# A change to a kernel

A Trainium2 kernel in Tile. Each change is traced through the code before it is run; then its result is given, and at the end why.

## The inputs

From the reference program:

~~~python
D_MODEL = 1024
BATCH = 1
SEQ = 512
DEPTH = 1
N_META = 16
CHUNK = 128
ROPE_BASE = 10000.0
EPS = 1e-6
MLA_HEADS = 8
MLA_Q_LORA = 384
MLA_KV_LORA = 256
MLA_NOPE = 64
MLA_ROPE = 32
MLA_V = 64
MLA_QK = MLA_NOPE + MLA_ROPE
RET_HEADS = 8
RET_DK = 64
RET_DV = 128
PEER_HEADS = 8
PEER_NKEYS = 128
PEER_EXPERTS = PEER_NKEYS * PEER_NKEYS
PEER_DQ = 128
PEER_TOPK = 16
PEER_BLOCK = 256
IN_SIZES = (MLA_Q_LORA, MLA_KV_LORA, MLA_ROPE, RET_HEADS * RET_DK, RET_HEADS * RET_DK,
            RET_HEADS * RET_DV, RET_HEADS * RET_DV, D_MODEL, D_MODEL)
IN_WIDTH = sum(IN_SIZES)
POOL_WINDOWS = (2, 4, 8, 16)
POOL_GROUPS = len(POOL_WINDOWS)
POOL_WIDTH = D_MODEL // 2
POOL_GW = POOL_WIDTH // POOL_GROUPS
N_HEADS = 16
HEAD_DIM = 64
N_KV_GROUPS = 2
HPG = N_HEADS // N_KV_GROUPS
NSA_WIDTH = N_HEADS * HEAD_DIM
KV_WIDTH = N_KV_GROUPS * HEAD_DIM
CMP_LEN = 32
CMP_STRIDE = 16
CMP_HIDDEN = 256
SEL_BLOCK = 64
N_SEL = 16
WINDOW = 512
Q_BLOCK = 64
SEL_BONUS = 1e4
NEG_INF = -1e30
def setup_inputs(seed=0):
    out = dict(first_inputs(seed))
    for name, value in second_inputs(seed + 1).items():
        if name != "x":
            out[name + "_2"] = value
    return out
def setup_inputs(seed=0):
    import zlib
    import numpy as np
    out = dict(_drawn_inputs(seed))
    spreads = {}
    factors = {'g_q_lora': 7.112,
     'g_kv_lora': 6.195,
     'g_qk_q': 7.521,
     'g_qk_k': 6.839,
     'g_ret_gn': 24.659,
     'pe_k_2': 57.013,
     'pe_v_2': 36.078,
     'g_ffn': 7.332,
     'norm_mix_2': 7.263,
     'pool_scale_2': 4.249,
     'w_ck1_2': 5.246,
     'w_ck2_2': 5.031,
     'norm_mlp_2': 3.056}
    for name, (base, spread) in spreads.items():
        noise = np.random.default_rng([zlib.crc32(name.encode()), seed]).standard_normal(out[name].shape)
        drawn = base * np.exp(spread * noise) if base else spread * noise
        out[name] = __import__('jax').numpy.asarray(drawn.astype(out[name].dtype))
    for name, factor in factors.items():
        out[name] = (out[name] * factor).astype(out[name].dtype)
    return out
~~~

## The kernel

This version passes the check below. Parts that the changes do not touch are left out, as marked.

~~~python
import math
from contextlib import ExitStack
import numpy as np
import concourse.bass as bass
import concourse.tile as tile
from concourse import mybir
F32 = mybir.dt.float32
F32R = mybir.dt.float32r
U32 = mybir.dt.uint32
I32 = mybir.dt.int32
AF = mybir.ActivationFunctionType
OP = mybir.AluOpType
AX = mybir.AxisListType
P = 128
T = 512
M = 16
L = T + M
NT = T // P
D = 1024
KD = D // P
EPS = 1e-6
NEG = -1e30
GT = 3
TD = 3 * P
TB = 16
NTB = TD // TB
SLOT = 8 * L
def _chunks(w, width):
    k, n = w.shape
    a = w.reshape(k // P, P, n // width, width).transpose(2, 1, 0, 3)
    return np.ascontiguousarray(a).reshape(n // width, P, (k // P) * width)
def _cols(v):
    return np.ascontiguousarray(np.asarray(v).reshape(-1, P).T)
def _rope_tab(pos, half, base=10000.0):
    inv = (np.float32(base) ** (-np.arange(half, dtype=np.float32) / np.float32(half))).astype(np.float32)
    ang = pos.astype(np.float32)[:, None] * inv[None, :]
    return np.cos(ang).astype(np.float32), np.sin(ang).astype(np.float32)
def _constants():
    f = np.float32
    ident = np.eye(P, dtype=f)
# ... lines 41 to 76 left out
C_ID, C_MASK, C_TRI, C_IOTA, C_INV, C_ONE, C_CMP = 0, 128, 640, 768, 896, 960, 964
R_MLA, R_NSA, R_CMP = 0, 320, 832
def _layout(i):
# ... lines 80 to 103 left out
    a["v_rows"] = np.ascontiguousarray(i["peer_v"][0])
    a["gcol"] = np.ascontiguousarray(np.concatenate([
        _cols(i["g_mix"][0]), _cols(i["g_q_lora"][0]), _cols(i["g_kv_lora"][0]), _cols(i["g_ffn"][0]),
        _cols(i["norm_mix_2"][0]), _cols(i["norm_mlp_2"][0]), _cols(i["norm_final_2"]),
# ... lines 108 to 117 left out
    a["w_pool"] = np.ascontiguousarray(i["w_pool_2"][0].transpose(1, 0, 2)).reshape(P, 512)
    pe = np.stack([i["pe_k_2"][0], i["pe_v_2"][0]], 0)
    pe = pe.transpose(2, 0, 1).reshape(64, 64)
    a["pe"] = np.ascontiguousarray(np.concatenate([pe, pe], 0))
# ... lines 122 to 132 left out
    a["w_f2"] = np.concatenate([_chunks(f2[b * 1024:(b + 1) * 1024], 256) for b in range(4)], 0)
    return a
G_MIX, G_QL, G_KVL, G_FFN, G_MIX2, G_MLP2, G_FIN, G_POOL = 0, 8, 11, 13, 21, 29, 37, 45
def build(tc, A, OUT, tap=None):
    nc = tc.nc
    es = ExitStack()
    V, S, G, TE = nc.vector, nc.scalar, nc.gpsimd, nc.tensor
    if tap is None:
        tap = lambda *a: None
    def pool(name, bufs=1, stack=es, **kw):
        return stack.enter_context(tc.tile_pool(name=name, bufs=bufs, **kw))
    cp = pool("cst")
    dp = pool("dram", space=bass.MemoryType.DRAM)
    banks = {}
    def psum(tag, n, stack):
        banks[tag] = (pool("psum" + tag, stack=stack, space=bass.MemoryType.PSUM, reuse_waits="tile"), n)
    def bank(tag, name):
        p, n = banks[tag]
        return p.tile([P, 512], F32, name=name, tag=tag, bufs=n)
    def mmps(name="mm"):
        return bank("mm", name)
    def tpps(name="tp"):
        return bank("tp", name)
    cst = cp.tile([P, 964 + NT * 64], F32, name="cstt")
    nc.sync.dma_start(cst, A["cst"])
    gcol = cp.tile([P, 49], F32, name="gcolt")
    nc.sync.dma_start(gcol, A["gcol"])
    rope = cp.tile([P, 960], F32, name="ropet")
    nc.sync.dma_start(rope, A["rope"])
    eps = cp.tile([P, 1], F32, name="epst")
    V.memset(eps, EPS)
    ident = cst[:, C_ID:C_ID + P]
    iota = cst[:, C_IOTA:C_IOTA + P]
    ones = cst[:, C_ONE:C_ONE + 1]
    flip = [0]
    def split(src, hi, lo, lo_eng=None):
        S.copy(hi, src)
        (lo_eng or V).tensor_tensor(lo, src, hi.bitcast(F32), op=OP.subtract)
    wts = {}
    def weight_pool(stack, words=2048, tag="w", bufs=2):
        wts[tag] = (pool("wts" + tag, stack=stack), words, bufs)
    def weights(ap, n, lo_pool=3, tag="w"):
        wp, words, bufs = wts[tag]
        raw = wp.tile([P, words], F32, name=tag + "r", bufs=bufs)
        nc.sync.dma_start(raw[:, :n], ap)
        hi = wp.tile([P, words], F32R, name=tag + "h", bufs=2)
        lo = wp.tile([P, words], F32R, name=tag + "l", bufs=2)
        flip[0] += 1
        if isinstance(lo_pool, int):
            lo_pool = V if flip[0] % lo_pool else G
        split(raw[:, :n], hi[:, :n], lo[:, :n], lo_pool)
        return hi, lo
    def kview(pair, kt, width):
        return tuple(t[:, :kt * width].rearrange("p (k c) -> p k c", k=kt) for t in pair)
    def mm3(out, l, r, first, last):
        (lh, ll), (rh, rl) = l, r
        TE.matmul(out, lh, rh, start=first, stop=False)
        TE.matmul(out, lh, rl, start=False, stop=False)
        TE.matmul(out, ll, rh, start=False, stop=last)
    def fm(out, w, act, c0, t0, n, kt=KD):
        for k in range(kt):
            mm3(out, (w[0][:, k, c0:c0 + P], w[1][:, k, c0:c0 + P]),
                (act[0][k][:, t0:t0 + n], act[1][k][:, t0:t0 + n]), k == 0, k == kt - 1)
    def tm(out, w, act, c0, n, t0, m, kt=KD):
        for k in range(kt):
            mm3(out, (act[0][k][:, t0:t0 + m], act[1][k][:, t0:t0 + m]),
                (w[0][:, k, c0:c0 + n], w[1][:, k, c0:c0 + n]), k == 0, k == kt - 1)
    def toks(n):
        return [(t, t * P, min(P, n - t * P)) for t in range((n + P - 1) // P)]
    def rstd_cols(sqs, n, width, out):
        ps = tpps(name="ssq")
        for t, t0, m in toks(n):
            for k, s in enumerate(sqs):
                TE.matmul(ps[:m, t:t + 1], s[:, t0:t0 + m], ones, start=k == 0, stop=k == len(sqs) - 1)
        for a, b, m in ((0, NT, P),) + (((NT, NT + 1, M),) if n > T else ()):
            S.activation(out[:m, a:b], ps[:m, a:b], AF.Sqrt, scale=1.0 / width, bias=eps[:m])
            V.reciprocal(out[:m, a:b], out[:m, a:b])
    def ks(t):
        return [t[:, k] for k in range(t.shape[1])]
    def norm_fm(src, n, g0, put, sq, xn, row):
        for k in range(KD):
            S.activation(sq[:, k, :n], src[:, k, :n], AF.Square)
        col = cp.tile([P, 8], F32, name="ncol", bufs=2)
        rstd_cols(ks(sq), n, D, col)
        ps = tpps(name="nb")
        for t, t0, m in toks(T):
            TE.matmul(ps[:, t0:t0 + m], col[:m, t:t + 1].to_broadcast([m, P]), ident, start=True, stop=True)
        S.copy(row[:, :T], ps)
        if n > T:
            ps = tpps(name="nb")
            TE.matmul(ps[:, :M], col[:M, NT:NT + 1].to_broadcast([M, P]), ident[:M, :M], start=True, stop=True)
            S.copy(row[:, T:n], ps[:, :M])
        for k in range(KD):
            V.scalar_tensor_tensor(xn[:, k, :n], src[:, k, :n], gcol[:, g0 + k:g0 + k + 1], row[:, :n],
                                   op0=OP.mult, op1=OP.mult)
            put(k, xn[:, k, :n])
    def put_split(hi, lo):
        def f(k, x):
            split(x, hi[k], lo[k], G if k % 3 == 2 else V)
        return f
    def rope_op(dst, src, c, sn, sp, shape, tp, add=None):
        m, h, w = shape
        hf = w // 2
        a = tp.tile([P, 256], F32, name="ropea", bufs=2)
        b = tp.tile([P, 256], F32, name="ropeb", bufs=2)
        a = a[:m, :h * w].rearrange("p (h d) -> p h d", h=h)
        b = b[:m, :h * w].rearrange("p (h d) -> p h d", h=h)
        if len(c) == 1:
            V.tensor_tensor(a, src, c[0], op=OP.mult)
        else:
            V.tensor_tensor(a[:, :, :hf], src[:, :, :hf], c[0], op=OP.mult)
            V.tensor_tensor(a[:, :, hf:], src[:, :, hf:], c[1], op=OP.mult)
        V.tensor_tensor(b[:, :, :hf], src[:, :, hf:], sn, op=OP.mult)
        V.tensor_tensor(b[:, :, hf:], src[:, :, :hf], sp, op=OP.mult)
        (add or G).tensor_tensor(dst, a, b, op=OP.add)
    def rope_tab(off, w, m, h):
        hf = w // 2
        c = rope[:m, off:off + w][:, None, :].to_broadcast([m, h, w])
        sn = rope[:m, off + w:off + w + hf][:, None, :].to_broadcast([m, h, hf])
        sp = rope[:m, off + w + hf:off + 2 * w][:, None, :].to_broadcast([m, h, hf])
        return (c,), sn, sp
    def big(pool_, name, dt=F32, words=SLOT):
        return pool_.tile([P, words], dt, name=name, tag="s")
    def two(tp, name="t2", dt=F32):
        return tp.tile([P, L], dt, name=name, tag="t2")
    h1 = cp.tile([P, KD, L], F32, name="h1")
    st = ExitStack()
    psum("mm", 6, st)
    psum("tp", 2, st)
    weight_pool(st)
    sp_ = pool("slots", bufs=6, stack=st)
    t2 = pool("mtwo", bufs=10, stack=st)
    tp = pool("mtmp", stack=st)
    tap("norm1")
    src = A["hT"].rearrange("p (k t) -> p k t", k=KD)
    for k in range(0, KD, 2):
        nc.sync.dma_start(h1[:, k:k + 2], src[:, k:k + 2])
    hn = tuple(ks(big(sp_, n, F32R).rearrange("p (k t) -> p k t", k=KD)) for n in ("hnh", "hnl"))
    gqk = tp.tile([P, 192], F32, name="gqkt")
    nc.sync.dma_start(gqk, A["gqk"].to_broadcast([P, 192]))
    norm_fm(h1, L, G_MIX, put_split(*hn), big(sp_, "sq").rearrange("p (k t) -> p k t", k=KD),
            big(sp_, "xn").rearrange("p (k t) -> p k t", k=KD), two(t2))
    tap("latent")
    def latent(t, wname, kt, g0, n, cols, pieces, rst):
        c = tuple(t[:, j * kt * n:(j + 1) * kt * n].rearrange("p (k t) -> p k t", k=kt) for j in range(2))
        sqs = []
        for k in range(kt):
            if k * P % cols == 0:
                w = kview(weights(A[wname][k * P // cols], KD * cols), KD, cols)
            s = two(t2)
            for a, b in pieces:
                ps = mmps()
                fm(ps[:, :b - a], w, hn, k * P % cols, a, b - a)
                g = gcol[:, g0 + k:g0 + k + 1]
                S.activation(c[0][:, k, a:b], ps[:, :b - a], AF.Copy, scale=g)
                V.scalar_tensor_tensor(c[1][:, k, a:b], ps[:, :b - a], g, c[0][:, k, a:b].bitcast(F32),
                                       op0=OP.mult, op1=OP.subtract)
                S.activation(s[:, a:b], ps[:, :b - a], AF.Square)
            sqs.append(s)
        rstd_cols(sqs, n, kt * P, rst)
        return tuple(map(ks, c))
    rq = tp.tile([P, 8], F32, name="rq")
    rkv = tp.tile([P, 8], F32, name="rkv")
    cq = latent(big(sp_, "cq", F32R), "w_cq", 3, G_QL, T, 128, ((0, T),), rq)
    ckv = latent(big(sp_, "ckv", F32R), "w_ckv", 2, G_KVL, L, 256, ((0, L // 2), (L // 2, L)), rkv)
    wk = two(t2)
    nc.sync.dma_start(wk[:, :KD * 32], A["w_kpe"][0])
    wkh, wkl = two(t2, "wkh", F32R), two(t2, "wkl", F32R)
    split(wk[:, :KD * 32], wkh[:, :KD * 32], wkl[:, :KD * 32])
    wkp = kview((wkh, wkl), KD, 32)
    kpe = tp.tile([P, 5, 32], F32, name="kpe")
    ssp = tp.tile([P, 8], F32, name="ssp")
    for t, t0, m in toks(L):
        ps = tpps(name="kpp")
        tm(ps[:m, :32], wkp, hn, 0, 32, t0, m)
        x = tp.tile([P, 2, 32], F32, name="kpx", bufs=2)
        S.activation(x[:m, 0], ps[:m, :32], AF.Square, accum_out=ssp[:m, t:t + 1])
        V.tensor_tensor(x[:m, 1], ps[:m, :32], gqk[:m, 160:192], op=OP.mult)
        rope_op(kpe[:m, t:t + 1], x[:m, 1:2], *rope_tab(R_MLA + 64 * t, 32, m, 1), (m, 1, 32), tp)
    tap("mlaq")
    qT = big(sp_, "qT").rearrange("p (h t) -> p h t", h=8)
    kT = big(sp_, "kT").rearrange("p (h t) -> p h t", h=8)
    ssq = tp.tile([P, NT, 8], F32, name="ssqq")
    for c in range(2):
        w = kview(weights(A["w_uq"][c], 3 * 384), 3, 384)
        for t, t0, m in toks(T):
# ... lines 319 to 321 left out
            s = two(t2)
            S.activation(s[:, :384], ps[:, :384], AF.Square)
            V.tensor_reduce(ssq[:, t, 4 * c:4 * c + 4], s[:, :384].rearrange("p (h d) -> p h d", h=4),
                            axis=AX.X, op=OP.add)
            q = two(t2)[:, :384].rearrange("p (h d) -> p h d", h=4)
            V.tensor_tensor(q[:, :, :64], pq[:, :, :64], gqk[:, None, :64].to_broadcast([P, 4, 64]), op=OP.mult)
            x = tp.tile([P, 4, 32], F32, name="qx", bufs=2)
# ... lines 329 to 334 left out
    sc = tp.tile([P, NT, 8], F32, name="scq")
    r2 = tp.tile([P, NT], F32, name="r2")
    V.tensor_tensor(r2, rq[:, :NT], rq[:, :NT], op=OP.mult)
    V.tensor_tensor(sc, ssq, r2[:, :, None].to_broadcast([P, NT, 8]), op=OP.mult)
    S.activation(sc, sc, AF.Sqrt, scale=1.0 / 96, bias=eps)
# ... lines 340 to 346 left out
    for t, t0, m in toks(L):
        for c in range(2):
# ... lines 349 to 357 left out
            rk = tp.tile([P, 4], F32, name="rk", bufs=2)[:m]
# ... lines 359 to 381 left out
    for i, t0, _ in toks(T):
        n = (i + 1) * P
        mx = tp.tile([P, 5, 8], F32, name="mx", bufs=2)
# ... lines 385 to 387 left out
        sm = tp.tile([P, 8, M], F32, name="sm", bufs=2)
# ... lines 389 to 416 left out
        pmt = tp.tile([P, P], F32, name="pmt", bufs=2)
        V.tensor_copy(pmt, pt[:, :P])
        TE.matmul(po, pmt, vm, start=False, stop=True, skip_group_check=True)
# ... lines 420 to 450 left out
        for t, t0, m in toks(L):
# ... lines 452 to 457 left out
    wst = tp.tile([P, 4, P], F32, name="wst")
    def state_add(k_, v_, m, first):
        for j in range(4):
            ps = tpps(name="kvp")
            TE.matmul(ps[:, :256], k_[:m, j * P:(j + 1) * P], v_(j)[:m], start=True, stop=True)
            for s in range(2):
                a, b = wst[s * 64:(s + 1) * 64, j], ps[s * 64:(s + 1) * 64, s * P:(s + 1) * P]
                if first:
                    V.tensor_copy(a, b)
                else:
                    V.tensor_tensor(a, b, a, op=OP.add)
    state_add(rkm, lambda j: rvm[j // 2][:, (j % 2) * 256:(j % 2 + 1) * 256], M, True)
    for t, t0, _ in toks(T):
# ... lines 471 to 478 left out
        for b in range(2):
            r = slice(b * 64, b * 64 + 64)
            ps = mmps()
            for j in range(4):
                TE.matmul(ps[:, j * P:(j + 1) * P], xT[1][r, j], xT[0][r, j], start=True, stop=True)
            sT = two(t2)[:, :512].rearrange("p (h c) -> p h c", h=4)
            V.tensor_tensor(sT, ps.rearrange("p (h c) -> p h c", h=4),
                            cst[:, None, C_TRI:C_TRI + P].to_broadcast([P, 4, P]), op=OP.mult)
            py = mmps()
            for j in range(4):
                o = py[:, j * P:(j + 1) * P]
                TE.matmul(o, sT[:, j], rv[:, t, (2 * j + b) * P:(2 * j + b + 1) * P], start=True, stop=False)
                TE.matmul(o, xT[0][r, j], wst[r, j], start=False, stop=True)
            st6 = tp.tile([P, 4, 6], F32, name="st6", bufs=2)
            mv = tp.tile([P, 4, 2], F32, name="mv", bufs=2)
# ... lines 494 to 496 left out
            rs = tp.tile([P, 4], F32, name="rs", bufs=2)
# ... lines 498 to 500 left out
            for j in range(4):
                V.tensor_scalar(y[:, t, (2 * j + b) * P:(2 * j + b + 1) * P], py[:, j * P:(j + 1) * P],
                                mv[:, j, 0:1], rs[:, j:j + 1], op0=OP.subtract, op1=OP.mult)
        if t + 1 < NT:
            state_add(rqk[1][:, t], lambda j: rv[:, t, j * 256:(j + 1) * 256], P, False)
    tap("retgate")
    for c in range(4):
        w = kview(weights(A["w_rg"][c], KD * 256), KD, 256)
        ggn = tp.tile([P, 256], F32, name="ggnt", bufs=2)
        nc.sync.dma_start(ggn, A["ggn"][:, c * 256:(c + 1) * 256].to_broadcast([P, 256]))
        for t, t0, m in toks(T):
            ps = mmps()
            tm(ps[:, :256], w, hn, 0, 256, t0, m)
            th = two(t2)[:, :256]
            S.activation(th, ps[:, :256], AF.Tanh, scale=0.5)
# ... lines 516 to 519 left out
    tap("y", y)
    yv_ = tuple(big(sp_, n, F32R)[:, :KD * T].rearrange("p (k t) -> p k t", k=KD) for n in ("yrh", "yrl"))
    yrT = tuple(map(ks, yv_))
    for t, t0, _ in toks(T):
        for c in range(2):
            pt = tpps()
            for j in range(4):
                TE.transpose(pt[:, j * P:(j + 1) * P], y[:, t, (4 * c + j) * P:(4 * c + j + 1) * P], ident)
            split(pt.rearrange("p (k t) -> p k t", k=4), yv_[0][:, 4 * c:4 * c + 4, t0:t0 + P],
                  yv_[1][:, 4 * c:4 * c + 4, t0:t0 + P])
    tap("merge1")
    def gated(wb, act, wg, act_g, kt):
        w = kview(weights(wg, KD * 256), KD, 256)
        th = []
        for j in range(2):
            ps = mmps()
            fm(ps, w, act_g, j * P, 0, T)
            x = two(t2)[:, :T]
            S.activation(x, ps, AF.Tanh, scale=0.5)
            th.append(x)
        w = kview(weights(wb, kt * 256), kt, 256)
        r = []
        for j in range(2):
            ps = mmps()
            fm(ps, w, act, j * P, 0, T, kt)
            V.scalar_tensor_tensor(th[j], th[j], 1.0, ps, op0=OP.add, op1=OP.mult)
            r.append(th[j])
        return r
    mg = (ks(big(sp_, "mgh", F32R)[:, :KD * T].rearrange("p (k t) -> p k t", k=KD)),
          [two(t2, "mgl", F32R)[:, :T] for _ in range(KD)])
    def merged(a, b, mg, d):
        G.tensor_tensor(a, a, b, op=OP.add)
        S.activation(mg[0][d], a, AF.Copy, scale=0.5)
        V.scalar_tensor_tensor(mg[1][d], a, 0.5, mg[0][d].bitcast(F32), op0=OP.mult, op1=OP.subtract)
    for c in range(4):
        a = gated(A["w_mla"][c], oT, A["w_za"][c], hn, 4)
        b = gated(A["w_ret"][c], yrT, A["w_zr"][c], hn, KD)
        for j in range(2):
            merged(a[j], b[j], mg, 2 * c + j)
    for c in range(4):
        w = kview(weights(A["w_mix"][c], KD * 256), KD, 256)
        for j in range(2):
            ps = mmps()
            fm(ps, w, mg, j * P, 0, T)
            hv = h1[:, 2 * c + j, :T]
            V.tensor_tensor(hv, ps, hv, op=OP.add)
    st.close()
    tap("h1", h1)
    tap("pnorm")
    st = ExitStack()
    psum("pu", 2, st)
    sts = ExitStack()
    psum("mm", 4, sts)
    psum("tp", 2, sts)
    tp = pool("ptmp", stack=st)
    weight_pool(st, 1024, "u")
    xs_ = tuple(tp.tile([P, KD, T], F32R, name=n) for n in ("xfh", "xfl"))
    xs = tuple(map(ks, xs_))
    xg = tp.tile([P, D], F32, name="xg")
    stn = ExitStack()
    tn = pool("ntmp", stack=stn)
    def put(k, x):
        split(x, xs[0][k], xs[1][k], G if k % 3 == 2 else V)
        pt = tpps()
        TE.transpose(pt[:, :P], x[:, GT * P:(GT + 1) * P], ident)
        S.copy(xg[:, k * P:(k + 1) * P], pt[:, :P])
    norm_fm(h1, T, G_FFN, put, tn.tile([P, KD, T], F32, name="sq"), tn.tile([P, KD, T], F32, name="xn"),
            tn.tile([P, T], F32, name="nrow"))
    stn.close()
    stn = ExitStack()
    tn = pool("ntmp2", stack=stn)
    tap("xfh", xs_[0]), tap("xfl", xs_[1])
    tap("pq")
    keys = tn.tile([P, P], F32, name="keyst")
    nc.sync.dma_start(keys, A["keys"])
    pq = tn.tile([P, 8, T], F32, name="pq")
    for j in range(8):
        w = kview(weights(A["w_pq"][j], KD * P, tag="u"), KD, P)
        ps = mmps()
        fm(ps, w, xs, 0, 0, T)
        S.copy(pq[:, j], ps)
    def top16(vals, idx, src, scratch):
        V.max(vals[:, 0:8], src)
        V.max_index(idx[:, 0:8], vals[:, 0:8], src)
        V.match_replace(scratch, vals[:, 0:8], src, -3e38)
        V.max(vals[:, 8:16], scratch)
        V.max_index(idx[:, 8:16], vals[:, 8:16], scratch)
    AHEAD = 32
    acts, done_u = {}, []
    def front(e):
        u = kview(weights(A["u_T"][e], D, G, "u"), KD, P)
        ps = bank("pu", "pu")
        fm(ps[:, :TD], u, xs, 0, 0, TD)
        acts[e] = tp.tile([P, TD], F32, name="act", bufs=AHEAD + 2)
        S.activation(acts[e], ps[:, :TD], AF.Gelu)
        done_u.append(e)
    tap("topk")
    ROWS = ((0, 1, 16), (1, 1, 8), (2, 1, 5), (3, 1, 4), (4, 1, 3), (5, 3, 2), (8, 8, 1))
    starts = [0, 16, 24, 29, 33, 36, 38, 40, 42]
    gd = dp.tile([NTB, P, P * TB], F32, name="gates")
    eg = tp.tile([P, 128], I32, name="eg")
    gg = tp.tile([P, 128], F32, name="gg")
    def topk(t, t0):
        val = tn.tile([P, 2, 8, 16], F32, name="tval", bufs=1)
        idx = tn.tile([P, 2, 8, 16], U32, name="tidx", bufs=1)
        for c in range(2):
            for b in range(2):
                ps = mmps()
                for h in range(4):
                    TE.matmul(ps[:, h * P:(h + 1) * P], pq[b * 64:b * 64 + 64, 4 * c + h, t0:t0 + P],
                              keys[b * 64:b * 64 + 64], start=True, stop=True)
                for h in range(4):
                    sc_ = tn.tile([P, P], F32, name="tscr", bufs=2)
                    top16(val[:, b, 4 * c + h], idx[:, b, 4 * c + h], ps[:, h * P:(h + 1) * P], sc_)
        cand = tn.tile([P, 8, 50], F32, name="cand", bufs=1)
# ... lines 635 to 640 left out
        sel = tn.tile([P, 8, 16], F32, name="sel", bufs=1)
        pos = tn.tile([P, 8, 16], U32, name="pos", bufs=1)
        for h in range(8):
            sc_ = tn.tile([P, P], F32, name="tscr", bufs=2)
            top16(sel[:, h], pos[:, h], cand[:, h], sc_[:, :50])
        gate = tn.tile([P, 8, 16], F32, name="gate", bufs=1)
        V.tensor_tensor(gate, sel, sel[:, :, 0:1].to_broadcast([P, 8, 16]), op=OP.subtract)
        S.activation(gate, gate, AF.Exp)
        gs = tn.tile([P, 8], F32, name="gs", bufs=1)
        V.tensor_reduce(gs, gate, axis=AX.X, op=OP.add)
        V.reciprocal(gs, gs)
        V.tensor_tensor(gate, gate, gs[:, :, None].to_broadcast([P, 8, 16]), op=OP.mult)
        pf = tn.tile([P, 128], F32, name="pf", bufs=1)
        V.tensor_copy(pf, pos.rearrange("p h j -> p (h j)"))
        af = tn.tile([P, 128], F32, name="af", bufs=1)
        bf = tn.tile([P, 128], F32, name="bf", bufs=1)
        V.tensor_scalar(af, pf, 42.0, 0.0, op0=OP.subtract, op1=OP.max)
        V.tensor_copy(bf, pf)
        for r in range(1, 9):
            x = tn.tile([P, 128], F32, name="rk1", bufs=2)
# ... lines 661 to 663 left out
        x = tn.tile([P, 128], F32, name="rk1", bufs=2)
        V.tensor_scalar(x, pf, 42.0, 0.0, op0=OP.subtract, op1=OP.max)
        V.tensor_tensor(bf, bf, x, op=OP.subtract)
        idf = tn.tile([P, 2, 128], F32, name="idf", bufs=1)
        V.tensor_copy(idf, idx.rearrange("p b h j -> p b (h j)"))
        ef = tn.tile([P, 2, 128], F32, name="ef", bufs=1)
        for b, rk_ in ((0, af), (1, bf)):
            iv = idf[:, b].rearrange("p (h r) -> p h r", h=8)
            for c in range(2):
                r_ = rk_[:, 64 * c:64 * c + 64, None]
                oh = tn.tile([P, 64, 16], F32, name="oh", bufs=1)
# ... lines 675 to 679 left out
                V.tensor_reduce(ef[:, b, 64 * c:64 * c + 64], oh, axis=AX.X, op=OP.add)
        if t == GT:
            V.scalar_tensor_tensor(ef[:, 0], ef[:, 0], float(P), ef[:, 1], op0=OP.mult, op1=OP.add)
            V.tensor_copy(eg, ef[:, 0])
            V.tensor_copy(gg, gate.rearrange("p h j -> p (h j)"))
            return
        pt = tpps()
        TE.transpose(pt[:, 0:P], ef[:, 0], ident)
        TE.transpose(pt[:, P:2 * P], ef[:, 1], ident)
        TE.transpose(pt[:, 2 * P:3 * P], gate.rearrange("p h j -> p (h j)"), ident)
        eT = tn.tile([P, 3, P], F32, name="eT", bufs=2)
        V.tensor_copy(eT, pt[:, :3 * P].rearrange("p (a t) -> p a t", a=3))
        for b0 in range(0, P, TB):
            stg = tn.tile([P, P, TB], F32, name="stg", bufs=2)
            for q0 in range(0, TB, 4):
                a1 = tn.tile([P, 2, 4, P], F32, name="oh12", bufs=2)
# ... lines 696 to 699 left out
                                eT[:, 2, b0 + q0:b0 + q0 + 4, None].to_broadcast([P, 4, P]), op=OP.mult)
                ps = mmps()
                for q in range(4):
                    TE.matmul(ps[:, q * P:(q + 1) * P], a1[:, 1, q], a1[:, 0, q], start=True, stop=True)
                S.copy(stg[:, :, q0:q0 + 4], ps.rearrange("p (q e) -> p e q", q=4))
            nc.sync.dma_start(gd[(t0 + b0) // TB], stg.rearrange("p e t -> p (e t)"))
    for t, t0, _ in toks(T):
        topk(t, t0)
    tap("eg", eg), tap("gg", gg)
    tap("ahead")
    while len(done_u) < AHEAD:
        front(len(done_u))
    stn.close()
    sts.close()
    tap("dense")
    tg = pool("gtmp", stack=st)
    weight_pool(st, 1024, "v")
    psum("py", 6, st)
    ag = tg.tile([P, 128], F32, name="ag")
    yg = tg.tile([P, D], F32, name="yg")
    py = [bank("py", f"py{j}") for j in range(6)]
    def gather(src, k):
        r = tg.tile([P, D], F32, name="row", bufs=4)
        G.indirect_dma_start(out=r, out_offset=None, in_=src,
                             in_offset=bass.IndirectOffsetOnAxis(ap=eg[:, k:k + 1], axis=0))
        return r
    def g_u(k):
        r = gather(A["u_rows"], k)
        V.scalar_tensor_tensor(r, r, 1.0, xg, op0=OP.mult, op1=OP.mult, accum_out=ag[:, k:k + 1])
        if k == 127:
            S.activation(ag, ag, AF.Gelu)
            V.tensor_tensor(ag, ag, gg, op=OP.mult)
    def g_v(k):
        r = gather(A["v_rows"], k)
        if k == 0:
            V.tensor_scalar(yg, r, ag[:, 0:1], None, op0=OP.mult)
        else:
            V.scalar_tensor_tensor(yg, r, ag[:, k:k + 1], yg, op0=OP.mult, op1=OP.add)
    NE = 4
    def back(e):
        if e % NE == 0:
            back.g = tg.tile([P, NTB, NE * TB], F32, name="gin", bufs=2)
            nc.sync.dma_start(back.g, gd[:, :, e * TB:(e + NE) * TB].rearrange("b p x -> p b x"))
        v = weights(A["v_rows"][e * P:(e + 1) * P], D, V, "v")
        a = acts.pop(e)
        av = a.rearrange("p (b t) -> p b t", b=NTB)
        V.tensor_tensor(av, av, back.g[:, :, (e % NE) * TB:(e % NE + 1) * TB], op=OP.mult)
        ah = tg.tile([P, TD], F32R, name="ah", bufs=2)
        al = tg.tile([P, TD], F32R, name="al", bufs=2)
# ... lines 749 to 753 left out
    with tc.manual_schedule(engines={mybir.EngineType.Pool}):
        for e in range(P):
            u1 = AHEAD + (e + 1) * (P - AHEAD) // P
            while len(done_u) < u1:
                front(len(done_u))
            back(e)
            for k in (2 * e, 2 * e + 1):
                g_u(k) if k < 128 else g_v(k - 128)
    tap("pback")
    for t in range(NT):
        for d in range(2):
            if t == GT:
                yv = yg[:, d * 512:(d + 1) * 512]
            else:
                yv = tp.tile([P, 512], F32, name="ysb", bufs=1)
                (S.copy if d else V.tensor_copy)(yv, py[2 * t + d])
            pt = bank("pu", "pt")
            for j in range(4):
                TE.transpose(pt[:, j * P:(j + 1) * P], yv[:, j * P:(j + 1) * P], ident)
            hv = h1[:, 4 * d:4 * d + 4, t * P:(t + 1) * P]
            V.tensor_tensor(hv, pt.rearrange("p (k t) -> p k t", k=4), hv, op=OP.add)
    st.close()
    tap("h2", h1)
    tap("n2")
    st = ExitStack()
    stp = ExitStack()
    psum("mm", 6, stp)
    psum("tp", 2, stp)
    weight_pool(st)
    sp_ = pool("slots2", bufs=7, stack=st)
    t2 = pool("atwo", bufs=6, stack=st)
    tp = pool("atmp", stack=st)
    def slot(name, dt=F32):
        return big(sp_, name, dt, KD * T).rearrange("p (k t) -> p k t", k=KD)
    hn = tuple(ks(slot(n, F32R)) for n in ("h2h", "h2l"))
    norm_fm(h1, T, G_MIX2, put_split(*hn), slot("sq"), slot("xn"), two(t2))
    tap("kv2")
    xc = []
    xs2 = slot("xc")
    kvs = big(sp_, "kvs", F32, KD * T)
    vcb = kvs[:, 3072:3584].rearrange("p (g a d) -> p g a d", g=2, a=4)
    w2 = kvs[:, 3584:3840]
    kcT = kvs[:, 3840:3904]
    w = kview(weights(A["w_kvc"][0], KD * 256), KD, 256)
    pe = tp.tile([P, 64], F32, name="pet")
    nc.sync.dma_start(pe, A["pe"])
    for x in range(2):
        ps = mmps()
        fm(ps, w, hn, x * P, 0, T)
        kc = two(t2)[:, :T]
        S.copy(kc, ps)
        xx = xs2.rearrange("p k t -> p (k t)")[:, x * D:(x + 1) * D].rearrange("p (l g n) -> p l g n", l=16, g=2)
        G.memset(xx, 0.0)
# ... lines 807 to 812 left out
        xc.append(xx)
    nc.sync.dma_start(w2, A["w_c2"])
    G.memset(vcb, 0.0)
    for x, wname in enumerate(("w_c1k", "w_c1v")):
        w1 = big(sp_, "wc1", F32, KD * T).rearrange("p (l c) -> p l c", l=16)
        nc.sync.dma_start(w1.rearrange("p l c -> p (l c)"), A[wname])
        hid = tp.tile([P, 2, 64], F32, name="hid", bufs=2)
        for m in range(2):
            ps = tpps()
            for l in range(16):
                TE.matmul(ps[:, :64], w1[:, l, m * P:(m + 1) * P], xc[x][:, l].rearrange("p g n -> p (g n)"),
                          start=l == 0, stop=l == 15)
            S.activation(hid[:, m], ps[:, :64], AF.Gelu_apprx_tanh)
        ps = tpps()
        for m in range(2):
            TE.matmul(ps[:64, :64], hid[:, m], w2[:, (2 * x + m) * 64:(2 * x + m + 1) * 64], start=m == 0, stop=m == 1)
        if x == 0:
            kd = tp.tile([64, 2, 64], F32, name="kd")
            rope_op(kd[:, 0:1], ps[:64, None, :64], *rope_tab(R_CMP, 64, 64, 1), (64, 1, 64), tp)
            V.tensor_copy(kd[:, 1], kd[:, 0])
            pt = tpps()
            TE.transpose(pt[:, :64], kd.rearrange("p a d -> p (a d)"), ident[:64, :64])
            V.tensor_copy(kcT, pt[:, :64])
        else:
            for g in range(2):
                for j in range(4):
                    V.tensor_copy(vcb[32 * j:32 * j + 32, g, j], ps[32 * g:32 * g + 32, :64])
    tap("kcT", kcT), tap("vcb", vcb)
    kT = kvs[:, :2048].rearrange("p (b g t) -> p b g t", b=2, g=2)
    vt = kvs[:, 2048:3072].rearrange("p (t b g d) -> p t b g d", t=NT, b=2, g=2)
    for br in range(2):
        w = kview(weights(A["w_kv"][br], KD * 256), KD, 256)
        for t, t0, m in toks(T):
# ... lines 846 to 848 left out
            kr = tp.tile([P, 2, 64], F32, name="kr", bufs=2)
# ... lines 850 to 861 left out
        for t, t0, m in toks(T):
# ... lines 863 to 871 left out
    gts = tp.tile([P, NT, 48], F32, name="gts")
    for t, t0, m in toks(T):
        ps = tpps()
        tm(ps[:, :48], wgp, hn, 0, 48, t0, m)
        S.activation(gts[:, t], ps[:, :48], AF.Tanh, scale=0.5)
    V.tensor_scalar(gts, gts, 1.0, 0.5, op0=OP.add, op1=OP.mult)
    gv = gts.rearrange("p t (h b) -> p t b h", b=3)
    tap("attn2")
    SC = 64.0 ** -0.5
    ysl = tuple(slot(n, F32R) for n in ("ynh", "ynl"))
    osl = slot("o2").rearrange("p k t -> p (k t)")
    for i, t0, _ in toks(T):
# ... lines 884 to 894 left out
        mc = tp.tile([P, 2, 16], F32, name="mc", bufs=2)
        V.tensor_reduce(mc[:, 0], cs, axis=AX.X, op=OP.max)
        V.tensor_tensor(cs, cs, mc[:, 0, :, None].to_broadcast([P, 16, 32]), op=OP.subtract)
        S.activation(cs, cs, AF.Exp, scale=SC)
# ... lines 899 to 915 left out
        for br in range(2):
            for g in range(2):
                po = mmps(name="po2")
                mx = tp.tile([P, 3, 8], F32, name="mx2", bufs=3)
                for h in range(8):
# ... lines 921 to 929 left out
                    S.activation(s[:, :n], s[:, :n], AF.Exp, scale=SC, bias=mx[:, 1, h:h + 1],
                                 accum_out=mx[:, 2, h:h + 1])
                    pt = tpps()
                    for j in range(i + 1):
                        TE.transpose(pt[:, j * P:(j + 1) * P], s[:, j * P:(j + 1) * P], ident)
                    pT = two(t2)
                    (V.tensor_copy if h % 3 == 2 else S.copy)(pT[:, :n], pt[:, :n])
                    for j in range(i + 1):
                        TE.matmul(po[:, h * 64:(h + 1) * 64], pT[:, j * P:(j + 1) * P], vt[:, j, br, g],
# ... lines 939 to 946 left out
        for c in range(2):
            pt = tpps()
            for j in range(4):
                TE.transpose(pt[:, j * P:(j + 1) * P], ov[:, (4 * c + j) * P:(4 * c + j + 1) * P], ident)
            split(pt.rearrange("p (k t) -> p k t", k=4), ysl[0][:, 4 * c:4 * c + 4, t0:t0 + P],
                  ysl[1][:, 4 * c:4 * c + 4, t0:t0 + P])
    tap("ynh", ysl[0]), tap("ynl", ysl[1])
    tap("pool2")
    wpl = two(t2)
    nc.sync.dma_start(wpl[:, :512], A["w_pool"])
    yps = slot("yps", F32R)
    yp = (ks(yps[:, :4]), ks(yps[:, 4:]))
    for c in range(2):
        w = kview(weights(A["w_u"][c], KD * 256), KD, 256)
        for j in range(2):
            g = 2 * c + j
            ps = mmps()
            fm(ps, w, hn, j * P, 0, T)
            u = two(t2)[:, :T]
            S.copy(u, ps)
            cur = u
            for e in range(g + 1):
# ... lines 969 to 977 left out
            ps = mmps()
            TE.matmul(ps, wpl[:, g * P:(g + 1) * P], d, start=True, stop=True)
            gg_ = gcol[:, G_POOL + g:G_POOL + g + 1]
            S.activation(yp[0][g], ps, AF.Copy, scale=gg_)
            V.scalar_tensor_tensor(yp[1][g], ps, gg_, yp[0][g].bitcast(F32), op0=OP.mult, op1=OP.subtract)
    tap("yps", yps)
    tap("merge2")
    mg = tuple(ks(slot(n, F32R)) for n in ("m2h", "m2l"))
    for c in range(4):
        a = gated(A["w_pp"][c], yp, A["w_gm"][c], hn, 4)
        b = gated(A["w_pn"][c], tuple(map(ks, ysl)), A["w_gm"][4 + c], hn, KD)
        for j in range(2):
            merged(a[j], b[j], mg, 2 * c + j)
    for c in range(4):
        w = kview(weights(A["w_out2"][c], KD * 256), KD, 256)
        for j in range(2):
            ps = mmps()
            fm(ps, w, mg, j * P, 0, T)
            V.tensor_tensor(h1[:, 2 * c + j, :T], ps, h1[:, 2 * c + j, :T], op=OP.add)
    st.close()
    tap("h3", h1)
    tap("ff")
    st = ExitStack()
    weight_pool(st)
    sp_ = pool("slots3", bufs=7, stack=st)
    t2 = pool("ftwo", bufs=5, stack=st)
    hn = tuple(ks(slot(n, F32R)) for n in ("h3h", "h3l"))
    norm_fm(h1, T, G_MLP2, put_split(*hn), slot("sq"), slot("xn"), two(t2))
    for b in range(4):
        f = tuple(ks(slot(n, F32R)) for n in ("fh", "fl"))
        for c in range(4):
            w = kview(weights(A["w_f1"][4 * b + c], KD * 256), KD, 256)
            for j in range(2):
                ps = mmps()
                fm(ps, w, hn, j * P, 0, T)
                r = two(t2)[:, :T]
                S.activation(r, ps, AF.Relu)
                V.tensor_tensor(r, r, r, op=OP.mult)
                split(r, f[0][2 * c + j], f[1][2 * c + j])
        for c in range(4):
            w = kview(weights(A["w_f2"][4 * b + c], KD * 256), KD, 256)
            for j in range(2):
                ps = mmps()
                fm(ps, w, f, j * P, 0, T)
                V.tensor_tensor(h1[:, 2 * c + j, :T], ps, h1[:, 2 * c + j, :T], op=OP.add)
    tap("fin")
    outv = OUT.rearrange("p (k t) -> p k t", k=KD)
    def put_out(k, x):
        nc.sync.dma_start(outv[:, k], x)
    norm_fm(h1, T, G_FIN, put_out, slot("sq"), slot("xn"), two(t2))
    st.close()
    stp.close()
    es.close()
def kernel(**inputs):
    import concourse.bacc as _bacc
    import concourse.tile as _tile
# ... lines 1034 to 1037 left out
    for name, a in _layout(inputs).items():
        arrays[f"in_{name}_dram"] = a
        aps[name] = nc.dram_tensor(f"in_{name}_dram", a.shape, _mybir.dt.from_np(a.dtype), kind="ExternalInput").ap()
    out = nc.dram_tensor("out_0_dram", (P, KD * T), F32, kind="ExternalOutput").ap()
# ... lines 1042 to 1044 left out
    got = r.results[0]["out_0_dram"]
    return np.ascontiguousarray(got.reshape(P, KD, T).transpose(2, 1, 0)).reshape(1, T, D)
~~~

## The check

Each version is built for the chip and then run in the instruction-level simulator with its race detector on. The run must end, and the outputs must be finite and agree with the reference within bounds. A version can fail by a data race, a semaphore race, a deadlock, NaN or inf, wrong values, a read of memory that it has not written, or a refusal by the build. The simulator fills memory that was never written with NaN and refuses most reads of bytes that still belong to an earlier tile. Tile gives a tile its slot at its first write; tiles of one tag take their slots in the order in which the code first writes them, while other ready work may be reordered; a deadlock over slots is found when the kernel is built. The race detector takes semaphore waits and drains, with what follows from them, as order. Queue order serves between TensorE's matmuls and transposes, except in the row-tile case below; on another engine it does not order a compute instruction's write after an earlier compute instruction's read, whatever the distance. It also counts as data races, when nothing orders them, two engines on one PSUM bank and 32-partition quadrant, reads included; two matmuls from different row tiles of one tiling mode into one bank and quadrant; and two Pool instructions in which different Q7 cores both read or both write the same 16 partitions, the cores being counted from each operand's start partition. A wait on an engine's compute instruction covers its earlier compute instructions. Most reads of SBUF or PSUM bytes last written under another tensor's name are refused, padding included.

## Change 1, to the kernel above

~~~diff
--- before.py
+++ after.py
@@ -140,12 +140,14 @@
     if tap is None:
         tap = lambda *a: None
     def pool(name, bufs=1, stack=es, **kw):
+        if kw.get("space") != bass.MemoryType.DRAM:
+            kw["reuse_waits"] = "tile"
         return stack.enter_context(tc.tile_pool(name=name, bufs=bufs, **kw))
     cp = pool("cst")
     dp = pool("dram", space=bass.MemoryType.DRAM)
     banks = {}
     def psum(tag, n, stack):
-        banks[tag] = (pool("psum" + tag, stack=stack, space=bass.MemoryType.PSUM, reuse_waits="tile"), n)
+        banks[tag] = (pool("psum" + tag, stack=stack, space=bass.MemoryType.PSUM), n)
     def bank(tag, name):
         p, n = banks[tag]
         return p.tile([P, 512], F32, name=name, tag=tag, bufs=n)
@@ -209,23 +211,36 @@
             V.reciprocal(out[:m, a:b], out[:m, a:b])
     def ks(t):
         return [t[:, k] for k in range(t.shape[1])]
-    def norm_fm(src, n, g0, put, sq, xn, row):
+    class Squares:
+        def __init__(self, tp, n):
+            self.tp, self.n, self.acc = tp, n, None
+        def add(self, x, eng=None):
+            q = two(self.tp, "sq")[:, :self.n]
+            S.activation(q, x, AF.Square)
+            if self.acc is None:
+                self.acc = q
+            else:
+                (eng or G).tensor_tensor(self.acc, self.acc, q, op=OP.add)
+        def row(self):
+            n = self.n
+            col = cp.tile([P, 8], F32, name="ncol", bufs=2)
+            rstd_cols([self.acc], n, D, col)
+            row = two(self.tp, "row")
+            ps = tpps(name="nb")
+            for t, t0, m in toks(T):
+                TE.matmul(ps[:, t0:t0 + m], col[:m, t:t + 1].to_broadcast([m, P]), ident, start=True, stop=True)
+            S.copy(row[:, :T], ps)
+            if n > T:
+                ps = tpps(name="nb")
+                TE.matmul(ps[:, :M], col[:M, NT:NT + 1].to_broadcast([M, P]), ident[:M, :M], start=True, stop=True)
+                S.copy(row[:, T:n], ps[:, :M])
+            return row[:, :n]
+    def norm_fm(src, sqs, g0, put):
+        row = sqs.row()
         for k in range(KD):
-            S.activation(sq[:, k, :n], src[:, k, :n], AF.Square)
-        col = cp.tile([P, 8], F32, name="ncol", bufs=2)
-        rstd_cols(ks(sq), n, D, col)
-        ps = tpps(name="nb")
-        for t, t0, m in toks(T):
-            TE.matmul(ps[:, t0:t0 + m], col[:m, t:t + 1].to_broadcast([m, P]), ident, start=True, stop=True)
-        S.copy(row[:, :T], ps)
-        if n > T:
-            ps = tpps(name="nb")
-            TE.matmul(ps[:, :M], col[:M, NT:NT + 1].to_broadcast([M, P]), ident[:M, :M], start=True, stop=True)
-            S.copy(row[:, T:n], ps[:, :M])
-        for k in range(KD):
-            V.scalar_tensor_tensor(xn[:, k, :n], src[:, k, :n], gcol[:, g0 + k:g0 + k + 1], row[:, :n],
-                                   op0=OP.mult, op1=OP.mult)
-            put(k, xn[:, k, :n])
+            xn = two(sqs.tp, "xn")[:, :sqs.n]
+            V.scalar_tensor_tensor(xn, src[k][:, :sqs.n], gcol[:, g0 + k:g0 + k + 1], row, op0=OP.mult, op1=OP.mult)
+            put(k, xn)
     def put_split(hi, lo):
         def f(k, x):
             split(x, hi[k], lo[k], G if k % 3 == 2 else V)
@@ -255,23 +270,30 @@
         return pool_.tile([P, words], dt, name=name, tag="s")
     def two(tp, name="t2", dt=F32):
         return tp.tile([P, L], dt, name=name, tag="t2")
-    h1 = cp.tile([P, KD, L], F32, name="h1")
+    xp = pool("xhalf")
+    def halves(name, tag, dt=F32):
+        h = [xp.tile([P, 4, L], dt, name=name, tag=tag, bufs=2) for _ in range(2)]
+        return h, [h[k // 4][:, k % 4] for k in range(KD)]
+    hd = dp.tile([KD, P, T], F32, name="hd")
     st = ExitStack()
     psum("mm", 6, st)
     psum("tp", 2, st)
     weight_pool(st)
-    sp_ = pool("slots", bufs=6, stack=st)
-    t2 = pool("mtwo", bufs=10, stack=st)
-    tp = pool("mtmp", stack=st)
+    sp_ = pool("slots", bufs=5, stack=st)
+    t2 = pool("mtwo", bufs=9, stack=st)
+    stm = ExitStack()
+    tp = pool("mtmp", stack=stm)
     tap("norm1")
     src = A["hT"].rearrange("p (k t) -> p k t", k=KD)
-    for k in range(0, KD, 2):
-        nc.sync.dma_start(h1[:, k:k + 2], src[:, k:k + 2])
-    hn = tuple(ks(big(sp_, n, F32R).rearrange("p (k t) -> p k t", k=KD)) for n in ("hnh", "hnl"))
+    _, h1 = halves("h1", "xa")
+    sqs = Squares(t2, L)
+    for k in range(KD):
+        nc.sync.dma_start(h1[k], src[:, k])
+        sqs.add(h1[k], V if k % 2 else G)
+    hn = (ks(big(sp_, "hnh", F32R).rearrange("p (k t) -> p k t", k=KD)), halves("hnl", "xb", F32R)[1])
     gqk = tp.tile([P, 192], F32, name="gqkt")
     nc.sync.dma_start(gqk, A["gqk"].to_broadcast([P, 192]))
-    norm_fm(h1, L, G_MIX, put_split(*hn), big(sp_, "sq").rearrange("p (k t) -> p k t", k=KD),
-            big(sp_, "xn").rearrange("p (k t) -> p k t", k=KD), two(t2))
+    norm_fm(h1, sqs, G_MIX, put_split(*hn))
     tap("latent")
     def latent(t, wname, kt, g0, n, cols, pieces, rst):
         c = tuple(t[:, j * kt * n:(j + 1) * kt * n].rearrange("p (k t) -> p k t", k=kt) for j in range(2))
@@ -528,6 +550,9 @@
             split(pt.rearrange("p (k t) -> p k t", k=4), yv_[0][:, 4 * c:4 * c + 4, t0:t0 + P],
                   yv_[1][:, 4 * c:4 * c + 4, t0:t0 + P])
     tap("merge1")
+    stm.close()
+    qst = ExitStack()
+    qp = pool("ntwo", bufs=4, stack=qst, side="right")
     def gated(wb, act, wg, act_g, kt):
         w = kview(weights(wg, KD * 256), KD, 256)
         th = []
@@ -556,15 +581,17 @@
         b = gated(A["w_ret"][c], yrT, A["w_zr"][c], hn, KD)
         for j in range(2):
             merged(a[j], b[j], mg, 2 * c + j)
+    sqs = Squares(qp, T)
     for c in range(4):
         w = kview(weights(A["w_mix"][c], KD * 256), KD, 256)
         for j in range(2):
             ps = mmps()
             fm(ps, w, mg, j * P, 0, T)
-            hv = h1[:, 2 * c + j, :T]
-            V.tensor_tensor(hv, ps, hv, op=OP.add)
+            k = 2 * c + j
+            V.tensor_tensor(h1[k][:, :T], ps, h1[k][:, :T], op=OP.add)
+            sqs.add(h1[k][:, :T], V if k == KD - 1 else G)
+            nc.sync.dma_start(hd[k], h1[k][:, :T])
     st.close()
-    tap("h1", h1)
     tap("pnorm")
     st = ExitStack()
     psum("pu", 2, st)
@@ -573,22 +600,17 @@
     psum("tp", 2, sts)
     tp = pool("ptmp", stack=st)
     weight_pool(st, 1024, "u")
-    xs_ = tuple(tp.tile([P, KD, T], F32R, name=n) for n in ("xfh", "xfl"))
-    xs = tuple(map(ks, xs_))
     xg = tp.tile([P, D], F32, name="xg")
-    stn = ExitStack()
-    tn = pool("ntmp", stack=stn)
+    xs = tuple([x[:, :T] for x in halves("xf", tag, F32R)[1]] for tag in ("xb", "xa"))
     def put(k, x):
         split(x, xs[0][k], xs[1][k], G if k % 3 == 2 else V)
         pt = tpps()
         TE.transpose(pt[:, :P], x[:, GT * P:(GT + 1) * P], ident)
         S.copy(xg[:, k * P:(k + 1) * P], pt[:, :P])
-    norm_fm(h1, T, G_FFN, put, tn.tile([P, KD, T], F32, name="sq"), tn.tile([P, KD, T], F32, name="xn"),
-            tn.tile([P, T], F32, name="nrow"))
-    stn.close()
+    norm_fm(h1, sqs, G_FFN, put)
+    qst.close()
     stn = ExitStack()
     tn = pool("ntmp2", stack=stn)
-    tap("xfh", xs_[0]), tap("xfl", xs_[1])
     tap("pq")
     keys = tn.tile([P, P], F32, name="keyst")
     nc.sync.dma_start(keys, A["keys"])
@@ -604,7 +626,7 @@
         V.match_replace(scratch, vals[:, 0:8], src, -3e38)
         V.max(vals[:, 8:16], scratch)
         V.max_index(idx[:, 8:16], vals[:, 8:16], scratch)
-    AHEAD = 32
+    AHEAD = 46
     acts, done_u = {}, []
     def front(e):
         u = kview(weights(A["u_T"][e], D, G, "u"), KD, P)
@@ -703,8 +725,8 @@
                     TE.matmul(ps[:, q * P:(q + 1) * P], a1[:, 1, q], a1[:, 0, q], start=True, stop=True)
                 S.copy(stg[:, :, q0:q0 + 4], ps.rearrange("p (q e) -> p e q", q=4))
             nc.sync.dma_start(gd[(t0 + b0) // TB], stg.rearrange("p e t -> p (e t)"))
-    for t, t0, _ in toks(T):
-        topk(t, t0)
+    for t in (GT, 0, 1, 2):
+        topk(t, t * P)
     tap("eg", eg), tap("gg", gg)
     tap("ahead")
     while len(done_u) < AHEAD:
@@ -760,6 +782,9 @@
             for k in (2 * e, 2 * e + 1):
                 g_u(k) if k < 128 else g_v(k - 128)
     tap("pback")
+    hh, h1 = halves("h2", "xb")
+    for k in range(KD):
+        nc.sync.dma_start(h1[k][:, :T], hd[k])
     for t in range(NT):
         for d in range(2):
             if t == GT:
@@ -770,23 +795,29 @@
             pt = bank("pu", "pt")
             for j in range(4):
                 TE.transpose(pt[:, j * P:(j + 1) * P], yv[:, j * P:(j + 1) * P], ident)
-            hv = h1[:, 4 * d:4 * d + 4, t * P:(t + 1) * P]
+            hv = hh[d][:, :, t * P:(t + 1) * P]
             V.tensor_tensor(hv, pt.rearrange("p (k t) -> p k t", k=4), hv, op=OP.add)
     st.close()
-    tap("h2", h1)
+    qst = ExitStack()
+    qp = pool("ntwo", bufs=4, stack=qst, side="right")
+    sqs = Squares(qp, T)
+    for k in range(KD):
+        sqs.add(h1[k][:, :T], V if k % 2 else G)
     tap("n2")
     st = ExitStack()
     stp = ExitStack()
     psum("mm", 6, stp)
     psum("tp", 2, stp)
     weight_pool(st)
-    sp_ = pool("slots2", bufs=7, stack=st)
+    sp_ = pool("slots2", bufs=6, stack=st)
     t2 = pool("atwo", bufs=6, stack=st)
-    tp = pool("atmp", stack=st)
+    stm = ExitStack()
     def slot(name, dt=F32):
         return big(sp_, name, dt, KD * T).rearrange("p (k t) -> p k t", k=KD)
-    hn = tuple(ks(slot(n, F32R)) for n in ("h2h", "h2l"))
-    norm_fm(h1, T, G_MIX2, put_split(*hn), slot("sq"), slot("xn"), two(t2))
+    hn = (ks(slot("h2h", F32R)), [x[:, :T] for x in halves("h2l", "xa", F32R)[1]])
+    norm_fm(h1, sqs, G_MIX2, put_split(*hn))
+    qst.close()
+    tp = pool("atmp", stack=stm)
     tap("kv2")
     xc = []
     xs2 = slot("xc")
@@ -982,27 +1013,33 @@
             V.scalar_tensor_tensor(yp[1][g], ps, gg_, yp[0][g].bitcast(F32), op0=OP.mult, op1=OP.subtract)
     tap("yps", yps)
     tap("merge2")
+    stm.close()
+    qst = ExitStack()
+    qp = pool("ntwo", bufs=4, stack=qst, side="right")
     mg = tuple(ks(slot(n, F32R)) for n in ("m2h", "m2l"))
     for c in range(4):
         a = gated(A["w_pp"][c], yp, A["w_gm"][c], hn, 4)
         b = gated(A["w_pn"][c], tuple(map(ks, ysl)), A["w_gm"][4 + c], hn, KD)
         for j in range(2):
             merged(a[j], b[j], mg, 2 * c + j)
+    sqs = Squares(qp, T)
     for c in range(4):
         w = kview(weights(A["w_out2"][c], KD * 256), KD, 256)
         for j in range(2):
             ps = mmps()
             fm(ps, w, mg, j * P, 0, T)
-            V.tensor_tensor(h1[:, 2 * c + j, :T], ps, h1[:, 2 * c + j, :T], op=OP.add)
+            k = 2 * c + j
+            V.tensor_tensor(h1[k][:, :T], ps, h1[k][:, :T], op=OP.add)
+            sqs.add(h1[k][:, :T], V if k == KD - 1 else G)
     st.close()
-    tap("h3", h1)
     tap("ff")
     st = ExitStack()
     weight_pool(st)
-    sp_ = pool("slots3", bufs=7, stack=st)
+    sp_ = pool("slots3", bufs=5, stack=st)
     t2 = pool("ftwo", bufs=5, stack=st)
-    hn = tuple(ks(slot(n, F32R)) for n in ("h3h", "h3l"))
-    norm_fm(h1, T, G_MLP2, put_split(*hn), slot("sq"), slot("xn"), two(t2))
+    hn = (ks(slot("h3h", F32R)), [x[:, :T] for x in halves("h3l", "xa", F32R)[1]])
+    norm_fm(h1, sqs, G_MLP2, put_split(*hn))
+    sqs = Squares(qp, T)
     for b in range(4):
         f = tuple(ks(slot(n, F32R)) for n in ("fh", "fl"))
         for c in range(4):
@@ -1019,12 +1056,16 @@
             for j in range(2):
                 ps = mmps()
                 fm(ps, w, f, j * P, 0, T)
-                V.tensor_tensor(h1[:, 2 * c + j, :T], ps, h1[:, 2 * c + j, :T], op=OP.add)
+                k = 2 * c + j
+                V.tensor_tensor(h1[k][:, :T], ps, h1[k][:, :T], op=OP.add)
+                if b == 3:
+                    sqs.add(h1[k][:, :T], V if k == KD - 1 else G)
     tap("fin")
     outv = OUT.rearrange("p (k t) -> p k t", k=KD)
     def put_out(k, x):
         nc.sync.dma_start(outv[:, k], x)
-    norm_fm(h1, T, G_FIN, put_out, slot("sq"), slot("xn"), two(t2))
+    norm_fm(h1, sqs, G_FIN, put_out)
+    qst.close()
     st.close()
     stp.close()
     es.close()
~~~

### Trace

1. The hunks in the diff's order.
 - `pool`/`psum`: every non-DRAM pool now gets `reuse_waits`.
 - `Squares` and the new `norm_fm`: one accumulated tile of squares, one `row` tile and one `xn` per k, all tag "t2" of the pool passed in.
 - `xhalf` pool: tags "xa" and "xb", `bufs=2` each, tiles [128,4,528]; h1 moves there; new DRAM tile `hd` [8,128,512].
 - norm1: slots 6→5, mtwo 10→9, h1 in "xa", hnl in "xb".
 - merge1: `stm` closed, `ntwo` (bufs=4, right side) opened; squares gathered and h1 stored to `hd`.
 - pnorm: `xs` is placed in halves of "xb" and "xa"; `ntmp` removed.
 - AHEAD 32→46; topk order becomes (3,0,1,2).
 - pback: h1 reloaded into "xb" from `hd`; residual add per half.
 - n2, merge2, ff, fin: pools resized, `Squares` used throughout, lo parts in "xa".

2. Pool arguments. `kw.get("space")` is None for SBUF pools and PSUM for the banks, so both get `reuse_waits="tile"`; the explicit argument in `psum` is gone, and no keyword appears twice. `two`, called inside `Squares`, is defined before the first call. This is sound.

3. `Squares` arithmetic. `add` writes q = x² and either keeps the first q as `acc` or adds in place on G or V, all in SBUF, legal for both. Eight squares summed, then `rstd_cols([self.acc], n, D, col)` gives one matmul per token tile with start and stop both true. That equals the old eight-matmul sum. For n=528, toks gives a fifth tile with m=16, and both column pieces are written before being read. The values agree.

4. norm1 slots. h1 takes both "xa" slots, hnl both "xb" slots. In mtwo, 9 slots hold `row` plus up to eight xn. Each xn is consumed by `split` into hnh (tag "s") and hnl (fresh). Nothing waits on a held slot. This drains freely.

5. pnorm slots. Question: can `xs` take its "xa" slots while h1 is still being read? The lines:
 `xs = tuple([x[:, :T] for x in halves("xf", tag, F32R)[1]] for tag in ("xb", "xa"))`,
 so xs[0] (hi) is "xb" and xs[1] (lo) is "xa".
 `put` does `split(x, xs[0][k], xs[1][k], ...)`: S writes hi, then V or G writes lo into xs[1][k].
 The "xb" side: its old owner hnl was last read by `gated` in merge1, which needs nothing from pnorm. Those slots come free.
 The "xa" side: both slots belong to h1 half 0 (k=0..3) and half 1 (k=4..7). `norm_fm(h1, sqs, G_FFN, put)` still reads h1: for each k, `V.scalar_tensor_tensor(xn, src[k]...)`.

6. Run by hand. qp has 4 slots under tag "t2". During merge1 they hold acc and the temporary q tiles. After `rstd_cols` acc is free, and `row` takes one slot, kept until the xn of k=7 reads it. Three slots remain.
 - k=0: xn0 takes slot 2. hi is written into "xb". The lo write `lo = src - hi` is the first write of the "xa" tile for half 0, so it needs an "xa" slot. h1 half 0 still has reads at k=1,2,3; half 1 has reads at k=4..7. It must wait.
 - k=1: xn1 takes slot 3; it reads h1[1]. Its lo goes to the same unallocated "xa" tile and waits.
 - k=2: xn2 takes slot 4; reads h1[2]; its lo waits too.
 - k=3: xn3 needs a fourth xn slot. Slots in use: row, xn0, xn1, xn2. Each xn is released only after all its accessors, including the lo subtraction that reads it.

7. Is there an escape? xn0 is freed by its lo subtraction; that waits for an "xa" slot; the earliest "xa" slot is h1 half 0, freed after the read at k=3; that read is the write of xn3, which waits for a release among xn0..xn2 or row. Row is held to k=7. Half 1 of h1 is freed later still, after k=7. Reordering other ready work does not help: the hi copies, the transposes into `xg` and the `hd` stores can all run, but none releases an xn while its lo is pending. acc's slot is already counted as free. With `bufs=4` the count is short by one: row plus four xn would be five. The cycle is closed and depends on no timing.

8. Question on step 6: could `row` share or finish earlier? `row` is read by every `V.scalar_tensor_tensor` through k=7, so no. Could the lo write land elsewhere? xs[1] is only "xa" with `bufs=2`. Neither does.

9. Remaining places. After pnorm, space in the dense phase: constants about 9000 B, xhalf 4×8448=33792, act 48×1536=73728, xg, eg, gg, ysb 7168, u weights 24576, then ag and yg 4608, row 16384, gin 12288, v weights 24576, ah/al 6144: about 212264 of about 212800 B. It is tight, and lines of `back` are left out, so the total cannot be made exact; on the printed lines it fits.

10. pback: "xb" is held by xs[0], whose last readers are the fronts; all 128 are done by then. The DMAs write h1[k][:, :T] in full before any read, and only :T is read later. `hd` was written by merge1's stores, and that order is a tracked dependence. `hh[d]` with 4 k-rows matches d's 4 chunks.

11. n2 and ff: here h1 is in "xb" and lo goes to "xa", whose old owners (xs[1], then h2l) have no reads in the running norm. The same four-slot `ntwo` drains there, since no lo waits on h1. fin: `put_out` DMAs each xn out, freeing it. Topk order only moves the GT tile first; `eg` and `gg` are written once. No fault arises in these.

12. Weighing. The slot cycle in pnorm is certain under the stated slot rule: three xn slots against a half of four chunks, with the lo destination in the very tag that h1 occupies. The build's scheduler meets it before anything runs. The tight space total is the next risk, only possible. The expectation is a deadlock over slots found at build.

Verdict before the run: it deadlocks (chance of passing: 6 in 100).

### Result

The version deadlocked.

~~~text
DeadlockException: Deadlock detected!
Tile xf_5098 (needed by I-5118, InstTensorTensor from kernel.py::172) is waiting for a slot of tag 'xa' of pool 'xhalf' (bufs=2); all of that tag's slots are held by h1_90, h1_91.
Tile xn_5136 (needed by I-5137, InstTensorScalarPtr from kernel.py::242) is waiting for a slot of tag 't2' of pool 'ntwo' (bufs=4); all of that tag's slots are held by row_5108, xn_5115, xn_5122, xn_5129.
Tile uh_5244 (needed by I-5246, InstTensorCopy from kernel.py::171) is waiting for a slot of tag 'uh' (without tag= or offset=, a tile's tag is its name) of pool 'wtsu' (bufs=2); all of that tag's slots are held by uh_5180, uh_5212.
Tile ur_5306 (needed by I-5307, InstDMACopy from kernel.py::179) is waiting for a slot of tag 'ur' (without tag= or offset=, a tile's tag is its name) of pool 'wtsu' (bufs=2); all of that tag's slots are held by ur_5242, ur_5274.
If the tiles on a line above must be live at the same time, raise bufs= for their tag or give some of them another tag.
  line 1083, in kernel: with _tile.TileContext(nc) as tc:
~~~

## Trying a fix

Steps 5 to 7 found this. Tile xf_5098, the first lo half, waits for `xa`, held by h1_90 and h1_91. Tile xn_5136 waits for `t2` of `ntwo`, whose four slots hold row_5108, xn_5115, xn_5122 and xn_5129. The `uh` and `ur` lines follow. Five slots are needed.

~~~diff
--- before.py
+++ after.py
@@ -553,5 +553,5 @@
     stm.close()
     qst = ExitStack()
-    qp = pool("ntwo", bufs=4, stack=qst, side="right")
+    qp = pool("ntwo", bufs=5, stack=qst, side="right")
     def gated(wb, act, wg, act_g, kt):
         w = kview(weights(wg, KD * 256), KD, 256)
~~~

With five slots, `row` and four `xn` tiles fit, so the last read of h1's first half can run, its `xa` slot comes free, and the four lo writes drain. The second half repeats this. The slot adds 2112 bytes: merge1 comes to about 206048 of about 212800. The other two `ntwo` pools need no fifth slot, and merge2 has no room for one. The dense phase, with about 500 bytes spare and left-out lines, is the main risk, along with faults hidden so far. Chance of passing: 85 in 100.

The patched version passed the check.

The pass confirms that five slots drain the pnorm normalisation and that the build finds room for the fifth; the patched version was not run on a chip. The patch cures the fault and adds no waits. It gives up 2112 bytes per partition while the first `ntwo` is open and no part of the change. The two later `ntwo` pools drain with four slots. That merge2 has no room for a fifth is arithmetic that no run tested.

## Why change 1 failed

The rule comes from the description of the check and from the message: a tile takes its slot at its first write, and, when all of that tag's slots are held, waits until a holder has had its last use. Where the source tiles hold every slot of the tag that a result is written into, and each intermediate lives until its result is written, the intermediates' tag must therefore hold all that is live until the source tile's last read. Before the change, `h1`, the two tiles of `xs_` and the whole `xn` were separate tiles, so no lo write waited for a read of `h1`.

On a chip. The build stops while the instructions are being ordered, so no program exists and nothing reaches a chip.

The trace in hindsight. The forecast before the run was right. Steps 5 to 7 decided it and hold; the message names the four holders that step 6 counted. The pass of the patched version bears out steps 9 to 11: the dense-phase space fits, which step 9 could not make exact because lines of `back` are left out, and the two later `ntwo` pools, still with `bufs=4`, drain. The trace did not foresee the weight tiles in the message, which look like consequences.

To carry over. When a change writes a result into a tag whose slots are still held by the source being read, count how many intermediate tiles must be live until the source tile's last read, plus any tile held throughout, and compare that with the `bufs` of the intermediates' tag.
